# A change to a kernel

A Trainium2 kernel in raw Bass. Each change is traced through the code before it is run; then its result is given, and at the end why.

## The inputs

From the reference program:

~~~python
D_MODEL = 1024
BATCH = 1
SEQ = 512
DEPTH = 2
CHUNK = 64
HEAD_DIM = 64
NORM_EPS = 1e-6
D_FF = 2816
A_HEADS = 4
A_LEFT_CHUNKS = 8
A_REL_PAST = 128
A_REL_SIZE = CHUNK + A_REL_PAST
B_HEADS = 4
B_CONV = 4
C_Q_HEADS = 8
C_KV_HEADS = 2
C_WINDOW = 128
C_WINDOW_CHUNKS = C_WINDOW // CHUNK
ROPE_THETA = 10000.0
N_BRANCH = 3
N_ADA = 9
A_W = A_HEADS * HEAD_DIM
B_W = B_HEADS * HEAD_DIM
C_QW = C_Q_HEADS * HEAD_DIM
C_KVW = C_KV_HEADS * HEAD_DIM
IN_SIZES = (A_W, A_W, A_W, 3 * B_W, B_W, B_HEADS, B_HEADS, C_QW, C_KVW, C_KVW, N_BRANCH * D_MODEL)
IN_TOTAL = 3 * A_W + 4 * B_W + 2 * B_HEADS + C_QW + 2 * C_KVW + N_BRANCH * D_MODEL
F32 = jnp.float32
kernel_name = 'hybrid_chunk_causal_encoder_block'
_drawn_inputs = setup_inputs
def setup_inputs(seed: int = 0) -> dict:
    key = jax.random.key(seed)
    ks = jax.random.split(key, 24)
    def nrm(k, shape, scale):
        return jax.random.normal(k, shape, jnp.float32) * scale
    def gain(k, shape):
        return 1.0 + 0.05 * jax.random.normal(k, shape, jnp.float32)
    dt = jnp.exp(jax.random.uniform(ks[12], (DEPTH, B_HEADS), jnp.float32, math.log(1e-3), math.log(1e-1)))
    return {
        'x': nrm(ks[0], (BATCH, SEQ, D_MODEL), 1.0),
        'c': nrm(ks[1], (BATCH, D_MODEL), 1.0),
        'ada_w': nrm(ks[2], (DEPTH, D_MODEL, N_ADA * D_MODEL), 0.5 * D_MODEL ** -0.5),
        'ada_b': nrm(ks[3], (DEPTH, N_ADA * D_MODEL), 0.1),
        'ffn1_norm_g': gain(ks[4], (DEPTH, D_MODEL)),
        'ffn1_w_in': nrm(ks[5], (DEPTH, D_MODEL, 2 * D_FF), D_MODEL ** -0.5),
        'ffn1_w_out': nrm(ks[6], (DEPTH, D_FF, D_MODEL), D_FF ** -0.5),
        'mix_norm_g': gain(ks[7], (DEPTH, D_MODEL)),
        'mix_w_in': nrm(ks[8], (DEPTH, D_MODEL, IN_TOTAL), D_MODEL ** -0.5),
        'a_rel_bias': nrm(ks[9], (DEPTH, A_HEADS, A_REL_SIZE), 0.5),
        'b_conv_w': nrm(ks[10], (DEPTH, B_CONV, 3 * B_W), B_CONV ** -0.5),
        'b_a_log': jnp.log(jax.random.uniform(ks[11], (DEPTH, B_HEADS), jnp.float32, 1.0, 16.0)),
        'b_dt_bias': dt + jnp.log(-jnp.expm1(-dt)),
        'b_norm_g': gain(ks[13], (DEPTH, HEAD_DIM)),
        'c_sinks': nrm(ks[14], (DEPTH, C_Q_HEADS), 1.0),
        'w_up_a': nrm(ks[15], (DEPTH, A_W, D_MODEL), A_W ** -0.5),
        'w_up_b': nrm(ks[16], (DEPTH, B_W, D_MODEL), B_W ** -0.5),
        'w_up_c': nrm(ks[17], (DEPTH, C_QW, D_MODEL), C_QW ** -0.5),
        'mix_w_out': nrm(ks[18], (DEPTH, D_MODEL, D_MODEL), D_MODEL ** -0.5),
        'ffn2_norm_g': gain(ks[19], (DEPTH, D_MODEL)),
        'ffn2_w_in': nrm(ks[20], (DEPTH, D_MODEL, 2 * D_FF), D_MODEL ** -0.5),
        'ffn2_w_out': nrm(ks[21], (DEPTH, D_FF, D_MODEL), D_FF ** -0.5),
        'final_norm_g': gain(ks[22], (D_MODEL,)),
    }
def setup_inputs(seed=0):
    import zlib
    import numpy as np
    out = dict(_drawn_inputs(seed))
    spreads = {}
    factors = {'ffn1_norm_g': 5.019,
     'mix_norm_g': 3.318,
     'a_rel_bias': 3.478,
     'b_norm_g': 6.765,
     'c_sinks': 46.651,
     'ffn2_norm_g': 5.062}
    for name, (base, spread) in spreads.items():
        noise = np.random.default_rng([zlib.crc32(name.encode()), seed]).standard_normal(out[name].shape)
        drawn = base * np.exp(spread * noise) if base else spread * noise
        out[name] = jnp.asarray(drawn.astype(out[name].dtype))
    for name, factor in factors.items():
        out[name] = (out[name] * factor).astype(out[name].dtype)
    return out
~~~

## The kernel

This version passes the check below. Parts that the changes do not touch are left out, as marked.

~~~python
from contextlib import ExitStack
import numpy as np
import concourse.bass as bass
from concourse import mybir
F32 = mybir.dt.float32
F32R = mybir.dt.float32r
ALU = mybir.AluOpType
ACT = mybir.ActivationFunctionType
AX = mybir.AxisListType
P = 128
D_MODEL, SEQ, DEPTH = 1024, 512, 2
CHUNK, HEAD = 64, 64
D_FF = 2816
EPS = 1e-6
KD = D_MODEL // P
TT = SEQ // P
NCH = SEQ // CHUNK
# ... lines 18 to 20 left out
ADA_LOTS = KD
# ... lines 22 to 39 left out
    def __init__(self, sem, per_layer, credit=0):
        self.sem, self.per_layer, self.credit = sem, per_layer, credit
    def at(self, layer, n):
        return layer * self.per_layer + (n + self.credit)
def encoder_kernel(nc, a, out):
    ctx = ExitStack()
    with ctx:
        base = [16512]
        def place(name, shape, dt, at=None):
            size = 4 * int(np.prod(shape[1:]))
            size = (size + 31) // 32 * 32
            off = base[0] if at is None else at
            if at is None:
                base[0] += size
            return nc.alloc_sbuf_tensor_at(name, shape, dt, offset=off)
        A0 = base[0]
        base[0] += 65536
        x = place("x", [P, KD, SEQ], F32)
        uh = place("uh", [P, KD, SEQ], F32R)
        ul = place("ul", [P, KD, SEQ], F32R)
# ... lines 60 to 64 left out
        ada_raw = place("ada_raw", [P, 2, KD * P], F32)
        ada_sum = place("ada_sum", [P, 6 * 24], F32)
        mod = place("mod", [P, 16], F32)
        gate_sum = place("gate_sum", [P, KD], F32)
        cond = place("cond", [P, KD * P], F32)
        ada_b = place("ada_b", [P, 6 * 24], F32)
# ... lines 71 to 76 stand in the diff
        eps = place("eps", [P, 2], F32)
        tri = place("tri", [P, P], F32)
        same_chunk = place("same_chunk", [P, P], F32)
        tri_c = place("tri_c", [P, CHUNK], F32)
        later_c = place("later_c", [P, CHUNK], F32)
        ident_c = place("ident_c", [P, CHUNK], F32)
        level_mask = place("level_mask", [P, LEVELS, CHUNK], F32)
        rot = place("rot", [P, P], F32)
        cos = place("cos", [P, SEQ], F32)
        sin = place("sin", [P, SEQ], F32)
# ... lines 87 to 96 left out
        mx = place("mx", [P, 64], F32)
        egl = place("egl", [P, TT, 2, 2], F32)
        root_tok = place("root_tok", [P, TT], F32)
        rstd_tok = place("rstd_tok", [P, TT], F32)
        ab_T = place("ab_T", [8, SEQ], F32)
        warm = place("warm", [P, 2], F32)
        gate_hold = place("gate_hold", [P, SEQ], F32)
        ssq = place("ssq", [P, SEQ], F32)
        sq = place("sq", [P, 2, SEQ], F32)
        h32 = place("h32", [P, 2, SEQ], F32, A0 + 57344)
        silu_s = place("silu_s", [P, 2, SEQ], F32, A0 + 61440)
        hh = place("hh", [P, KMAX, SEQ], F32R, A0)
        hl = place("hl", [P, KMAX, SEQ], F32R, A0 + KMAX * 2048)
        t_buf = place("t_buf", [P, 4, SEQ], F32, A0 + 49152)
        ada0 = place("ada0", [P, 16, KD * P], F32, A0)
        oh = place("oh", [P, KD, SEQ], F32R, A0)
        ol = place("ol", [P, KD, SEQ], F32R, A0 + 16384)
        W0 = A0 + 32768
        bp = place("bp", [P, 8, SEQ], F32, W0)
# ... lines 116 to 118 left out
        wT = place("wT", [P, 2, SEQ], F32, A0)
# ... lines 120 to 122 left out
        Tm = place("Tm", [P, 8, CHUNK], F32, A0 + 26624)
        Um = place("Um", [P, 8, CHUNK], F32, A0 + 28672)
        Ym = place("Ym", [P, 8, CHUNK], F32, A0 + 30720)
        cT = place("cT", [P, 8, CHUNK], F32, A0 + 20480)
        eg = place("eg", [P, 2, 2, P], F32, A0 + 22528)
        pc = place("pc", [P, 6, SEQ], F32, W0)
# ... lines 129 to 134 stand in the diff
        sco = place("sco", [P, 8, 2 * P], F32, W0 + 16384)
        pT = place("pT", [P, TT, SEQ], F32, W0 + 24576)
        up_m = place("up_m", [P, 5, SEQ], F32, W0 + 12288)
        assert base[0] <= 229368, base[0]
        PS = ctx.enter_context(nc.psum_tensor("PS", [P, 8, SEQ], F32))
        gates_dram = nc.dram_tensor("gates_dram", (24, P, SEQ), F32, kind="Internal").ap()
        def sig(name, per_layer=0, credit=0):
            return Signal(ctx.enter_context(nc.semaphore(name)), per_layer, credit)
        arrived = [sig(f"arrived{j}", 16 * UNITS // RAW) for j in range(RAW)]
        hi_ready = sig("hi_ready", UNITS, RAW)
        lo_ready = sig("lo_ready", UNITS, RAW)
        unit_done = sig("unit_done", UNITS, 2)
        consts_in = sig("consts_in")
        tables_in = sig("tables_in")
# ... lines 149 to 155 stand in the diff
        mod_done = sig("mod_done", 3)
        gate_sum_done = sig("gate_sum_done", 3)
        gate_mods_done = sig("gate_mods_done", 3)
        mods_done = sig("mods_done", 3)
        bias_masked = sig("bias_masked", 1)
        norm_mm = sig("norm_mm", 3)
        rstd_mm = sig("rstd_mm", 3)
        root_done = sig("root_done", 3)
        rstd_done = sig("rstd_done", 3)
        t_done = sig("t_done", 24)
        uh_done = sig("uh_done", 24)
        ul_done = sig("ul_done", 24)
# ... lines 168 to 172 left out
        sq_done = sig("sq_done", 24)
        ssq_done = sig("ssq_done", 18)
# ... lines 175 to 251 left out
        out_done = [sig(f"out_done{j}") for j in range(2)]
        block = ctx.enter_context(nc.Block())
        def out_index(l, sub, half, d):
            return (0, 16, 24)[sub] + (8 * half if sub != 1 else 0) + d
        @block.sync
        def _(e):
            e.dma_start(cond[:, :], a["c"].broadcast_to([P, KD * P])).then_inc(cond_in.sem, 16)
# ... lines 259 to 273 stand in the diff
                e.wait_ge(lo_ready.sem, n)
                e.dma_start(raw[:, j, 0:K * P], src).then_inc(arrived[j].sem, 16)
            for l in range(DEPTH):
# ... lines 277 to 283 stand in the diff
                        with e.Fori(0, 2) as i:
                            for j in range(4):
                                load(l, m0 + i, j, a[f"{name}_out{half}"][l * 8 + 4 * i + j], F)
                        m0 += 2
                ffn(0, "ffn1")
                e.wait_ge(x_done.sem, x_done.at(l, 0))
                e.dma_start(ab_raw[:, :, :], a["w_ab"][l]).then_inc(layer_in.sem, 16)
# ... lines 291 to 294 left out
                with e.Fori(0, 11) as i:
                    for j in range(4):
                        load(l, MIX // RAW + i, j, a["mix_in"][l * 44 + 4 * i + j], KD)
                with e.Fori(0, 2) as i:
                    for j in range(4):
                        load(l, U_UP // RAW + i, j, a["mix_up"][l * 8 + 4 * i + j], KD)
                with e.Fori(0, 2) as i:
                    for j in range(4):
                        load(l, U_OUT // RAW + i, j, a["mix_out"][l * 8 + 4 * i + j], KD)
                ffn(2 * SUB, "ffn2")
            for d in range(KD):
                e.wait_ge(out_ready.sem, d + 1)
                e.dma_start(out[:, d, :], x[:, d, :]).then_inc(out_done[d % 2].sem, 16)
            for j in range(2):
# ... lines 309 to 319 stand in the diff
                           (ident_c, "ident_c"), (rot, "rot"), (cos, "cos"),
                           (sin, "sin"), (c_mask, "c_mask"), (a_mask, "a_mask")):
                e.dma_start(t[:, :], a[src]).then_inc(tables_in.sem, 16)
            e.dma_start(level_mask[:, :, :], a["level_mask"]).then_inc(tables_in.sem, 16)
            def load_unit(l, i, j, u):
                e.wait_ge(ada_step.sem, l * ADA_LAYER + 2 * i + (j + ADA_FIRST - 1))
                e.dma_start(ada_raw[:, j, :], a["ada_w"][u]).then_inc(ada_in[j].sem, 16)
            for l in range(DEPTH):
                with e.Fori(0, ADA_MAIN // 2) as i:
                    for j in range(2):
                        load_unit(l, i, j, l * ADA_LAYER + 2 * i + (ADA_FIRST + j))
                with e.Fori(ADA_MAIN // 2, ADA_LAYER // 2) as i:
# ... lines 332 to 334 left out
        def _(e):
            e.wait_ge(consts_in.sem, 16 * 6)
# ... lines 337 to 348 left out
            def first_pair(l, n, banks, there):
                e.wait_ge(lo_ready.sem, n + (2 + RAW))
                for k in range(KD):
                    there(k)
                    for j in range(2):
                        for w, v in ((wh, uh), (wh, ul), (wl, uh)):
                            mm = e.matmul(PS[:, banks[j], :], w[:, j, k * P:(k + 1) * P], v[:, k, :],
                                          start=(k == 0 and w is wh and v is uh), stop=(k == KD - 1 and w is wl))
                        if k == KD - 1:
                            mm.then_inc(unit_done.sem, 1)
            def settle():
                e.sem_inc(settled.sem, 1)
            def norm(l, s):
                e.wait_ge(ssq_done.sem, ssq_done.at(l, 6 * (s + 1)))
                for t in range(TT):
                    e.matmul(PS[:, 6, t:t + 1], ssq[:, t * P:(t + 1) * P], ones_mean[:, 0:1],
                             start=t == 0, stop=False)
                e.wait_ge(sq_done.sem, sq_done.at(l, 8 * (s + 1)))
                for t in range(TT):
                    mm = e.matmul(PS[:, 6, t:t + 1], sq[:, 1, t * P:(t + 1) * P], ones_mean[:, 0:1],
                                  start=False, stop=t == TT - 1)
                mm.then_inc(norm_mm.sem, 1)
                e.wait_ge(rstd_done.sem, rstd_done.at(l, s + 1))
                for t in range(TT):
                    mm = e.matmul(PS[:, 6, t * P:(t + 1) * P], rstd_tok[:, t:t + 1].broadcast_to([P, P]), ident[:, :],
                                  start=True, stop=True)
                mm.then_inc(rstd_mm.sem, 1)
            def ffn(l, s, first):
                base_f = 22 * (s // 2)
                n0 = first
                for half, F in enumerate(F_HALF):
                    def in_unit(i, j):
                        n = l * UNITS + 4 * i + (n0 + j)
                        f = l * 44 + 2 * i + (base_f + F_HALF[0] * half + j // 2)
                        e.wait_ge((h_done if j % 2 else silu_done).sem, f + 1)
                        unit(l, n, j, KD, (0, 2, 1, 3)[j], uh, ul)
                    if half == 0:
                        e.wait_ge(h_done.sem, h_done.at(l, base_f - 1))
                        first_pair(l, l * UNITS + n0, (0, 2),
                                   lambda k: e.wait_ge(ul_done.sem, ul_done.at(l, 8 * s + k + 1)))
                        in_unit(0, 2)
                        in_unit(0, 3)
                    with e.Fori(1 - half, F // 2) as i:
                        for j in range(4):
                            in_unit(i, j)
                    n0 += 2 * F
                    fs = base_f + (F_HALF[0] if half == 0 else 22)
                    with e.Fori(0, 2) as i:
                        for j in range(4):
                            n = l * UNITS + 4 * i + (n0 + j)
                            e.wait_ge(x_done.sem, l * 40 + 4 * i + (out_index(l, s, half, j) + 1))
                            def h_there(k):
                                if k >= F - 2:
                                    e.wait_ge(hl_done.sem, hl_done.at(l, fs - (F - 1 - k)))
                            unit(l, n, j, F, 4 + j % 2, hh, hl, h_there if j == 0 else None)
                    n0 += 8
            def mixing(l):
                def proj(m):
                    e.wait_ge(in_done.sem, l * 44 + (m + 1))
                    unit(l, l * UNITS + (MIX + m), m, KD, m % 4, uh, ul)
                at_quarter = [0]
                def gates(quarters):
                    for _ in range(quarters):
# ... lines 412 to 419 left out
                        unit(l, l * UNITS + (MIX + m), m, KD, gate_bank(g), uh, ul,
                             ks=range(2 * part, 2 * part + 2))
                def proj_a(i, ks=range(KD)):
                    if ks[0] == 0:
                        e.wait_ge(in_done.sem, in_done.at(l, M_A + i))
                    unit(l, l * UNITS + (MIX + M_A + i), M_A + i, KD, 7, uh, ul, ks=ks)
                e.wait_ge(in_done.sem, l * 44 + 2)
                first_pair(l, l * UNITS + MIX, (0, 1), lambda k: e.wait_ge(ul_done.sem, ul_done.at(l, 8 + k + 1)))
# ... lines 428 to 430 left out
                for k in range(KD):
                    for v, w in ((uh, ab_hi), (ul, ab_hi), (uh, ab_lo)):
                        mm = e.matmul(PS[0:8, 6, :], w[:, k, :], v[:, k, :],
                                      start=(k == 0 and v is uh and w is ab_hi), stop=(k == KD - 1 and w is ab_lo))
                mm.then_inc(ab_mm.sem, 1)
                for i in range(4):
                    proj(9 + i)
                    if i == 0:
                        e.wait_ge(tables_in.sem, 16 * 11)
                        e.wait_ge(ab_copied.sem, ab_copied.at(l, 1))
                        for t in range(TT):
                            mm = e.transpose(PS[:, 6, 8 * t:8 * t + 8], ab_T[:, t * P:(t + 1) * P], ident[0:8, 0:8])
# ... lines 443 to 446 left out
                    e.matmul(PS[:, 4 + i % 2, :], same_chunk[:, :], sq[:, i % 2, :], start=True, stop=True)\
# ... lines 448 to 503 left out
                def by_token(t):
# ... lines 505 to 508 left out
                    for y in range(4):
                        mm = e.transpose(PS[:, 4, y * P:(y + 1) * P], bp[:, 2 + y, t * P:(t + 1) * P], ident[:, :])
# ... lines 511 to 742 left out
        def steps(e, l, first, count, K, nxt, split, use, but_last=False):
# ... lines 744 to 762 left out
        def _(e):
            def split(l, m0, i, j, K):
                e.wait_ge(arrived[j].sem, l * (16 * UNITS // RAW) + 16 * i + 16 * (m0 + 1))
                e.wait_ge(unit_done.sem, l * UNITS + 4 * i + (4 * m0 + j + 1))
                e.activation(wh[:, j % 2, 0:K * P], raw[:, j, 0:K * P], ACT.Copy).then_inc(hi_ready.sem, 1)
            def multiplied(l, n, i=0):
                e.wait_ge(unit_done.sem, l * UNITS + 4 * i + (n + 3))
            def square(l, s, d):
                if d >= 3:
                    e.wait_ge(ssq_done.sem, ssq_done.at(l, 6 * (s + 1) + d - 2))
                e.activation(ssq[:, :] if d == 0 else sq[:, d % 2, :], x[:, d, :], ACT.Square).then_inc(sq_done.sem, 1)
# ... lines 774 to 777 left out
            def root(l, s):
                e.wait_ge(norm_mm.sem, norm_mm.at(l, s + 1))
                e.activation(root_tok[:, :], PS[:, 6, 0:TT], ACT.Sqrt, bias=eps[:, 0:1]).then_inc(root_done.sem, 1)
            def norm(l, s, n):
                root(l, s)
                splits(l, s, n)
                e.wait_ge(mods_done.sem, mods_done.at(l, s + 1))
                for k in range(KD):
                    e.wait_ge(t_done.sem, t_done.at(l, 8 * s + k + 1))
                    e.activation(uh[:, k, :], t_buf[:, k % 4, :], ACT.Identity, bias=mod[:, k:k + 1])\
                        .then_inc(uh_done.sem, 1)
            def ffn(l, s, first, last):
                base_f = 22 * (s // 2)
                for half, F in enumerate(F_HALF):
# ... lines 792 to 804 left out
                    def use_out(i, j):
                        if half == 1:
                            d = 4 * i + j
                            if d == 1:
                                e.activation(warm[:, 0:1], eps[:, 0:1], ACT.Sqrt)
                            e.wait_ge(x_done.sem, x_done.at(l, out_index(l, s, half, d) + 1))
                            square(l, s, d)
                    steps(e, l, first, 8, F, KD if half == 0 or not last else None, split, use_out, half == 1)
                    first += 8
            def mixing(l):
                e.wait_ge(layer_in.sem, layer_in.at(l, 80))
                e.activation(ab_hi[:, :, :], ab_raw[:, :, :], ACT.Copy).then_inc(ab_hi_done.sem, 1)
                def ahead(n):
                    split(l, (n + 2) // 4, 0, (n + 2) % 4, KD)
# ... lines 819 to 826 left out
                def gate_step(g):
# ... lines 828 to 833 left out
                    hold = (gate_hold, ssq)[g % 2]
# ... lines 835 to 839 left out
                def ab_nonlinear():
# ... lines 841 to 843 left out
                    e.activation(sc[:, 96:112], sc[:, 80:96], ACT.Exp, scale=-1.0).then_inc(ab_a.sem, 1)
                    e.activation(sc[:, 224:228], small[:, 4:8], ACT.Exp).then_inc(ab_a.sem, 1)
                    e.wait_ge(ab_a.sem, ab_a.at(l, 2))
                    e.activation(sc[:, 112:128], sc[:, 96:112], ACT.Ln, bias=eps[:, 1:2]).then_inc(ab_a.sem, 1)
# ... lines 848 to 850 left out
                for m in range(14):
# ... lines 852 to 854 left out
                    if 1 <= m <= 6:
                        e.wait_ge(conv_done.sem, conv_done.at(l, m))
                        e.activation(bp[:, m - 1, :], t_buf[:, (m - 1) % 2, :], ACT.Silu).then_inc(conv_silu.sem, 1)
                    if 8 <= m <= 11:
# ... lines 859 to 862 left out
                        e.activation(sq[:, i % 2, :], bp[:, i, :], ACT.Square).then_inc(l2_sq.sem, 1)
                    if 9 <= m <= 12:
# ... lines 865 to 868 left out
                        e.activation(h32[:, i % 2, :], PS[:, 4 + i % 2, :], ACT.Sqrt, bias=eps[:, 0:1])\
# ... lines 870 to 908 left out
                for i in range(2):
                    e.activation(sq[:, i, :], bp[:, 4 + i, :], ACT.Square).then_inc(on_sq.sem, 1)
                for i in range(2):
                    e.wait_ge(on_mm.sem, on_mm.at(l, i + 1))
                    e.activation(h32[:, i, :], PS[:, 4 + i, :], ACT.Sqrt, scale=1.0 / HEAD, bias=eps[:, 0:1])\
# ... lines 914 to 923 left out
                for t in range(TT):
                    lo = 0 if t else P
                    e.wait_ge(negmax_done.sem, negmax_done.at(l, t + 1))
                    for h in range(8):
                        e.activation(sco[:, h, lo:256], sco[:, h, lo:256], ACT.Exp, bias=mx[:, 16 + h:17 + h],
# ... lines 929 to 964 left out
                for t in range(TT):
                    w = (t + 1) * P
                    e.wait_ge(negmax_done.sem, negmax_done.at(l, 4 + t + 1))
                    for h in range(4):
                        sh = sco[:, 2 * h:2 * h + 2, :].rearrange("p a n -> p (a n)")
                        last = e.activation(sh[:, 0:w], sh[:, 0:w], ACT.Exp, bias=mx[:, 16 + h:17 + h],
# ... lines 971 to 991 left out
                for d in range(KD):
# ... lines 993 to 999 left out
                    e.activation(uh[:, d, :], up_m[:, 3 + d % 2, :], ACT.Copy).then_inc(mh_done.sem, 1)
                for d in range(KD):
                    if d < KD - 1:
                        ahead(U_OUT + d)
                    if d == 1:
                        e.activation(warm[:, 0:1], eps[:, 0:1], ACT.Sqrt)
                    e.wait_ge(x_done.sem, x_done.at(l, out_index(l, 1, 0, d) + 1))
                    square(l, 1, d)
# ... lines 1008 to 1019 stand in the diff
                norm(l, 2, 2 * SUB)
                ffn(l, 2, 2 * SUB, True)
            root(DEPTH, 0)
        @block.vector
        def _(e):
            TTo, TS, STT = e.tensor_tensor, e.tensor_scalar, e.scalar_tensor_tensor
            def split(l, m0, i, j, K):
                e.wait_ge(hi_ready.sem, l * UNITS + 4 * i + (4 * m0 + j + 1 + RAW))
                TTo(wl[:, j % 2, 0:K * P], raw[:, j, 0:K * P], wh[:, j % 2, 0:K * P], ALU.subtract)\
                    .then_inc(lo_ready.sem, 1)
            def multiplied(l, n, i=0):
                e.wait_ge(unit_done.sem, l * UNITS + 4 * i + (n + 3))
            def add_square(l, s, d):
                if d == 0 or d == KD - 1:
                    return
                e.wait_ge(sq_done.sem, sq_done.at(l, 8 * (s + 1) + d + 1))
                if d >= 2:
                    e.wait_ge(ssq_done.sem, ssq_done.at(l, 6 * (s + 1) + d - 1))
                TTo(ssq[:, :], ssq[:, :], sq[:, d % 2, :], ALU.add).then_inc(ssq_done.sem, 1)
            def inverse_root(l, s):
                e.wait_ge(root_done.sem, root_done.at(l, s + 1))
                e.reciprocal(rstd_tok[:, :], root_tok[:, :]).then_inc(rstd_done.sem, 1)
            def norm(l, s, n):
                e.wait_ge(ada_step.sem, ada_step.at(l, (0, 32, 56)[s]))
                q, v = bass.ds(l * 3 + s, 1), bass.ds(l * 72 + 24 * s, 16)
                TTo(mod[:, :], ada_sum[:, v], ada_b[:, v], ALU.add).then_inc(mod_done.sem, 1)
                e.wait_ge(mod_done.sem, mod_done.at(l, s + 1))
                STT(out=scale_eff[:, :], in0=mod[:, 8:16], scalar=1.0,
                    in1=norm_g[:, q, :].rearrange("p a n -> p (a n)"), op0=ALU.add, op1=ALU.mult)\
                    .then_inc(mods_done.sem, 1)
                e.wait_ge(mods_done.sem, mods_done.at(l, s + 1))
                inverse_root(l, s)
                if s == 0:
                    split(l, n // 4, 0, 0, KD)
                split(l, n // 4, 0, 1, KD)
                e.wait_ge(rstd_mm.sem, rstd_mm.at(l, s + 1))
                def scaled(k):
                    if k >= 4:
                        e.wait_ge(ul_done.sem, ul_done.at(l, 8 * s + k - 3))
                    STT(out=t_buf[:, k % 4, :], in0=x[:, k, :], scalar=scale_eff[:, k:k + 1], in1=PS[:, 6, :],
                        op0=ALU.mult, op1=ALU.mult).then_inc(t_done.sem, 1)
                scaled(0)
                scaled(1)
                for k in range(KD):
                    e.wait_ge(uh_done.sem, uh_done.at(l, 8 * s + k + 1))
                    STT(out=ul[:, k, :], in0=t_buf[:, k % 4, :], scalar=mod[:, k:k + 1], in1=uh[:, k, :],
                        op0=ALU.add, op1=ALU.subtract).then_inc(ul_done.sem, 1)
                    if k + 2 < KD:
                        scaled(k + 2)
            def ada_unit(l, pair, j, u):
                e.wait_ge(ada_in[j].sem, l * (16 * ADA_LAYER // 2) + 16 * pair + 16)
                STT(out=ada_raw[:, j, :], in0=ada_raw[:, j, :], scalar=1.0, in1=cond[:, :], op0=ALU.mult, op1=ALU.mult,
                    accum_out=ada_sum[:, bass.ds(u, 1)]).then_inc(ada_step.sem, 1)
# ... lines 1073 to 1076 left out
            def gate_mods(l, s):
                e.wait_ge(ada_step.sem, ada_step.at(l, (8, 32, 56)[s]))
                v = bass.ds(l * 72 + (24 * s + 16), KD)
                TTo(gate_sum[:, :], ada_sum[:, v], ada_b[:, v], ALU.add).then_inc(gate_sum_done.sem, 1)
                e.wait_ge(gate_sum_done.sem, gate_sum_done.at(l, s + 1))
                TS(gate_eff[:, :], gate_sum[:, :], 1.0 if s == 1 else 0.5, None, ALU.mult)\
                    .then_inc(gate_mods_done.sem, 1)
                e.wait_ge(gate_mods_done.sem, gate_mods_done.at(l, s + 1))
            def residual(l, s, half, d, bank):
                STT(out=x[:, d, :], in0=PS[:, bank, :], scalar=gate_eff[:, d:d + 1], in1=x[:, d, :],
                    op0=ALU.mult, op1=ALU.add).then_inc(x_done.sem, 1)
            def ffn(l, s, first, last):
                base_f = 22 * (s // 2)
                for half, F in enumerate(F_HALF):
                    f0 = base_f + F_HALF[0] * half
                    def use_in(i, j):
# ... lines 1093 to 1095 left out
                        multiplied(l, first + j, i)
                        e.wait_ge(silu_done.sem, f + 3)
                        TTo(h32[:, j // 2, :], silu_s[:, j // 2, :], PS[:, 2 + j // 2, :], ALU.mult)\
# ... lines 1099 to 1101 left out
                        TTo(hl[:, slot, :].rearrange("p a n -> p (a n)"), h32[:, j // 2, :],
                            hh[:, slot, :].rearrange("p a n -> p (a n)"), ALU.subtract).then_inc(hl_done.sem, 1)
                        if s == 0:
                            for b in range(2):
                                ada_main(l, 2 * i + (j // 2 + 16 * half), b)
                        elif half == 0:
                            ada_next(l, i + ADA_MAIN // 2, j // 2)
                    steps(e, l, first, 2 * F, KD, F, split, use_in)
                    first += 2 * F
                    if half == 0:
                        gate_mods(l, s)
                    def use_out(i, j):
                        multiplied(l, first + j, i)
                        residual(l, s, half, 4 * i + j, 4 + j % 2)
                        if half == 1:
                            add_square(l, s, 4 * i + j)
                        if s == 0 and (half == 0 or i == 0):
                            ada_main(l, 2 * i + (j // 2 + 12 + 14 * half), j % 2)
                        elif s == 2 and half == 0 and j % 2:
                            ada_next(l, i + (ADA_MAIN // 2 + 6), j // 2)
                    steps(e, l, first, 8, F, KD if half == 0 or not last else None, split, use_out, half == 1)
                    first += 8
            def mixing(l):
                def ahead(n):
                    split(l, (n + 2) // 4, 0, (n + 2) % 4, KD)
                def ab_decay():
                    e.wait_ge(ab_a.sem, ab_a.at(l, 4))
                    STT(out=sc[:, 192:208], in0=sc[:, 64:80], scalar=0.0, in1=sc[:, 112:128], op0=ALU.max, op1=ALU.add)\
                        .then_inc(ab_v.sem, 1)
                    e.wait_ge(ab_v.sem, ab_v.at(l, 3))
                    STT(out=by_t(0), in0=by_t(192), scalar=-1.0,
                        in1=sc[:, 224:228].unsqueeze(1).broadcast_to([P, TT, 4]), op0=ALU.mult, op1=ALU.mult)\
# ... lines 1134 to 1136 left out
                TTo(ab_lo[:, :, :], ab_raw[:, :, :], ab_hi[:, :, :], ALU.subtract).then_inc(ab_lo_done.sem, 1)
                by_t = lambda c: sc[:, c:c + 16].rearrange("p (t s) -> p t s", t=TT)
                for m in range(14):
                    if m >= 10:
# ... lines 1141 to 1144 left out
                        STT(out=bp[:, i, :], in0=bp[:, i, :], scalar=HEAD ** -0.5 if i < 2 else 1.0,
                            in1=h32[:, i % 2, :], op0=ALU.mult, op1=ALU.mult).then_inc(qk_done.sem, 1)
                    if m == 13:
# ... lines 1148 to 1151 left out
                        TTo(sc[:, 208:224], sc[:, 144:160], sc[:, 128:144], ALU.subtract).then_inc(ab_v.sem, 1)
                    ahead(MIX + m)
                    if m < 6:
# ... lines 1155 to 1157 left out
                        y, v = t_buf[:, m % 2, :], bp[:, m, :]
                        TS(y, v, conv_w[:, m, 3:4], None, ALU.mult).then_inc(conv_step.sem, 1)
                        for back in (1, 2, 3):
                            e.wait_ge(conv_step.sem, conv_step.at(l, 3 * m + back))
                            STT(out=y[:, back:], in0=v[:, :SEQ - back], scalar=conv_w[:, m, 3 - back:4 - back],
                                in1=y[:, back:], op0=ALU.mult, op1=ALU.add)\
                                .then_inc((conv_step if back < 3 else conv_done).sem, 1)
                    if m == 6:
                        TTo(a_bias[:, :, :], a_bias[:, :, :], a_mask[:, :].unsqueeze(1).broadcast_to([P, 4, 2 * P]),
                            ALU.add).then_inc(bias_masked.sem, 1)
# ... lines 1168 to 1170 left out
                    if m == 9:
# ... lines 1172 to 1174 left out
                        TTo(by_t(64), sc[:, 32:64].rearrange("p (t s) -> p t s", t=TT)[:, :, 0:4],
                            small[:, 0:4].unsqueeze(1).broadcast_to([P, TT, 4]), ALU.add).then_inc(ab_v.sem, 1)
                gate_mods(l, 1)
                e.wait_ge(ab_a.sem, ab_a.at(l, 7))
                TTo(sc[:, 192:208], sc[:, 16:32], sc[:, 176:192], ALU.mult).then_inc(ab_v.sem, 1)
# ... lines 1180 to 1186 left out
                def differences(q):
                    e.wait_ge(gcb_mm.sem, gcb_mm.at(l, q + 1))
                    TTo(lT[q][:, :, :], ps8(4 if q else 5), sc[:, 128 + 8 * q:136 + 8 * q].unsqueeze(2)
                        .broadcast_to([P, 8, CHUNK]), ALU.subtract).then_inc(diff_done.sem, 1)
                def products(q, x2, dst):
                    for par in range(2):
                        last = TTo(dst[:, :, 2 * par:2 * par + 2, :],
                                   PS[:, 2 + par, 256 * x2:256 * x2 + 256].rearrange("p (t a n) -> p t a n", t=2, a=2),
                                   tiles(dcy)[:, :, 2 * par:2 * par + 2, :], ALU.mult)
# ... lines 1196 to 1200 left out
                def lower(q):
# ... lines 1202 to 1204 left out
                    TTo(lT[q][:, :, :], lT[q][:, :, :], ps8(4 if q else 6), ALU.mult).then_inc(lt_done.sem, 1)
                def decayed_q(q):
# ... lines 1207 to 1210 left out
                    TTo(v, v, eg[:, :, :, :], ALU.mult).then_inc(qe_done.sem, 1)
                def tokens(t):
# ... lines 1213 to 1215 left out
                    TTo(slots(v_beta[:, tp, :, :]), heads(PS[:, 4, 256:512]), per_head(16 + 4 * t), ALU.mult)
                    TTo(slots(k_beta[:, tp, :, :]), heads(PS[:, 4, 0:256]), per_head(192 + 4 * t), ALU.mult)
                    TTo(slots(k_dec[:, t, :, :]), heads(PS[:, 4, 0:256]), per_head(160 + 4 * t), ALU.mult)\
                        .then_inc(tok_done.sem, 1)
                def rope(i):
                    e.wait_ge(rot_mm.sem, rot_mm.at(l, i + 1))
                    TTo(sq[:, i % 2, :], PS[:, 2 + i // 4, :], sin[:, :], ALU.mult).then_inc(rot_step.sem, 1)
                    TTo(ct[i][:, :], ct[i][:, :], cos[:, :], ALU.mult).then_inc(rot_step.sem, 1)
                    e.wait_ge(rot_step.sem, rot_step.at(l, 2 * i + 2))
                    TTo(ct[i][:, :], ct[i][:, :], sq[:, i % 2, :], ALU.add).then_inc(rope_done.sem, 1)
# ... lines 1226 to 1229 left out
                for q in range(PAIRS):
                    e.wait_ge(lt_done.sem, lt_done.at(l, q + 1))
                    def blocks(lv):
# ... lines 1233 to 1237 left out
                        TTo(cT[:, :, :], lT[q][:, :, :], by_s(level_mask[:, lv, :]), ALU.mult).then_inc(ct_done.sem, 1)
# ... lines 1239 to 1242 left out
                    TTo(Um[:, :, :], by_s(ident_c[:, :]), cT[:, :, :], ALU.subtract).then_inc(u_done.sem, 1)
                    for lv in range(LEVELS):
                        g = LEVELS * q + lv
                        if lv == 0:
                            e.wait_ge(y_mm.sem, y_mm.at(l, g + 1))
                            TTo(Tm[:, :, :], by_s(ident_c[:, :]), ps8(7), ALU.subtract).then_inc(tm_done.sem, 1)
# ... lines 1249 to 1253 left out
                        if lv >= 1:
                            e.wait_ge(z_mm.sem, z_mm.at(l, 5 * q + lv))
                            if lv < LEVELS - 1:
                                TTo(Tm[:, :, :], Tm[:, :, :], ps8(7), ALU.subtract).then_inc(tm_done.sem, 1)
                            e.wait_ge(u_done.sem, u_done.at(l, g))
                            TTo(Um[:, :, :], Um[:, :, :], ps8(6), ALU.subtract).then_inc(u_done.sem, 1)
# ... lines 1260 to 1274 left out
                for n in range(NCH):
                    t, pb = n // 2, 64 * (n % 2)
                    e.wait_ge(ws_mm.sem, ws_mm.at(l, n + 1))
                    for par in range(2):
                        v = u_val[pb:pb + 64, t, 2 * par:2 * par + 2, :]
                        last = TTo(v, v, PS[pb:pb + 64, 2 + par, 0:2 * HEAD].rearrange("p (a n) -> p a n", a=2),
                                   ALU.subtract)
# ... lines 1282 to 1285 left out
                    for pair in range(2):
                        last = STT(out=st[:, n + 1, pair, :], in0=st[:, n, pair, :], scalar=egl[:, t, pair, n % 2:n % 2 + 1],
                                   in1=PS[:, 4 + n % 2, pair * HEAD:(pair + 1) * HEAD], op0=ALU.mult, op1=ALU.add)
# ... lines 1289 to 1292 left out
                def normalised(i):
# ... lines 1294 to 1296 left out
                    STT(out=bp[:, 4 + i, :], in0=bp[:, 4 + i, :], scalar=small[:, 8:9], in1=h32[:, i, :],
                        op0=ALU.mult, op1=ALU.mult).then_inc(on_step.sem, 1)
                    e.wait_ge(on_step.sem, on_step.at(l, 3 * i + 2))
                    e.wait_ge(on_silu.sem, on_silu.at(l, i + 1))
                    TTo(bp[:, 4 + i, :], bp[:, 4 + i, :], bp[:, 6 + i, :], ALU.mult).then_inc(on_step.sem, 1)
                def normalised_lo(i):
                    e.wait_ge(ob_hi.sem, ob_hi.at(l, i + 1))
                    TTo(ol[:, 2 + i, :], bp[:, 4 + i, :], oh[:, 2 + i, :], ALU.subtract).then_inc(ob_lo.sem, 1)
                def scaled_scores_c(t):
# ... lines 1306 to 1309 left out
                    STT(out=sco[:, :, lo:256], in0=PS[:, 0:4, :].rearrange("p b (c n) -> p (b c) n", c=2)[:, :, lo:256],
                        scalar=HEAD ** -0.5, in1=c_mask[:, :].unsqueeze(1).broadcast_to([P, 8, 2 * P])[:, :, lo:256],
                        op0=ALU.mult, op1=ALU.add).then_inc(bias_done.sem, 1)
# ... lines 1313 to 1317 left out
                    TS(mx[:, 16:24], mx[:, 8:16], -1.0, None, ALU.mult).then_inc(negmax_done.sem, 1)
                    TTo(mx[:, 24:32], small[:, 16:24], mx[:, 8:16], ALU.subtract).then_inc(s_step.sem, 1)
                def probs_c(t):
                    lo = 0 if t else P
                    e.wait_ge(exp_done.sem, exp_done.at(l, t + 1))
                    TTo(mx[:, 48:56], mx[:, 32:40], mx[:, 40:48], ALU.add).then_inc(s_step.sem, 1)
# ... lines 1324 to 1326 left out
                    TTo(sco[:, :, lo:256], sco[:, :, lo:256],
                        mx[:, 56:64].unsqueeze(2).broadcast_to([P, 8, 2 * P])[:, :, lo:256], ALU.mult)\
                        .then_inc(prob_done.sem, 1)
                def output_lo_c(t):
                    e.wait_ge(o_hi.sem, o_hi.at(l, t + 1))
                    TTo(ol[:, 4:8, t * P:(t + 1) * P], PS[:, 6, :].rearrange("p (a n) -> p a n", a=4),
                        oh[:, 4:8, t * P:(t + 1) * P], ALU.subtract).then_inc(o_lo.sem, 1)
# ... lines 1334 to 1350 left out
                def scaled_scores_a(t):
# ... lines 1352 to 1354 left out
                    if near:
                        for h in range(4):
                            TS(sA[:, h, 0:near], PS[:, h, 0:near], HEAD ** -0.5, a_far[:, h:h + 1], ALU.mult, ALU.add)
                    STT(out=sA[:, :, near:w], in0=PS[:, 0:4, near:w], scalar=HEAD ** -0.5,
                        in1=a_bias[:, :, 256 - (w - near):256], op0=ALU.mult, op1=ALU.add).then_inc(bias_done.sem, 1)
# ... lines 1360 to 1362 left out
                    TS(mx[:, 16:20], mx[:, 0:4], -1.0, None, ALU.mult).then_inc(negmax_done.sem, 1)
                def probs_a(t):
# ... lines 1365 to 1368 left out
                    TTo(sA[:, :, 0:w], sA[:, :, 0:w], mx[:, 56:60].unsqueeze(2).broadcast_to([P, 4, w]), ALU.mult)\
                        .then_inc(prob_done.sem, 1)
                def output_lo_a(t):
                    e.wait_ge(o_hi.sem, o_hi.at(l, 4 + t + 1))
                    TTo(ol[:, 0:2, t * P:(t + 1) * P], PS[:, 6, 0:256].rearrange("p (a n) -> p a n", a=2),
                        oh[:, 0:2, t * P:(t + 1) * P], ALU.subtract).then_inc(o_lo.sem, 1)
# ... lines 1375 to 1383 left out
                def merged_lo(d):
                    e.wait_ge(mh_done.sem, mh_done.at(l, d + 1))
                    TTo(ul[:, d, :], up_m[:, 3 + d % 2, :], uh[:, d, :], ALU.subtract).then_inc(ml_done.sem, 1)
                for d in range(KD):
# ... lines 1388 to 1392 left out
                    for b in range(3):
                        last = TTo(up_m[:, b, :], g_in[d % 2][b][:, :], PS[:, 3 * (d % 2) + b, :], ALU.mult)
# ... lines 1395 to 1397 left out
                    TTo(up_m[:, 0, :], up_m[:, 0, :], up_m[:, 1, :], ALU.add).then_inc(merge_step.sem, 1)
# ... lines 1399 to 1401 left out
                    TTo(up_m[:, 3 + d % 2, :], up_m[:, 0, :], up_m[:, 2, :], ALU.add).then_inc(merge_step.sem, 1)
# ... lines 1403 to 1405 left out
                for d in range(KD):
                    n = U_OUT + d
                    if d < KD - 1:
                        ahead(n)
                    multiplied(l, n)
                    residual(l, 1, 0, d, 6 + d % 2)
# ... lines 1412 to 1426 stand in the diff
                norm(l, 2, 2 * SUB)
                ffn(l, 2, 2 * SUB, True)
            inverse_root(DEPTH, 0)
            e.wait_ge(rstd_mm.sem, 3 * DEPTH + 1)
            for d in range(KD):
                STT(out=x[:, d, :], in0=x[:, d, :], scalar=final_g[:, d:d + 1], in1=PS[:, 6, :],
                    op0=ALU.mult, op1=ALU.mult).then_inc(out_ready.sem, 1)
def _units(w, cols):
    L, K, _ = w.shape
# ... lines 1436 to 1440 left out
def _layout(i):
# ... lines 1442 to 1445 left out
    o["x"] = _cols(i["x"].reshape(SEQ, D_MODEL)).transpose(0, 2, 1)
    o["c"] = i["c"].reshape(1, D_MODEL)
    o["ada_w"] = np.ascontiguousarray(i["ada_w"].transpose(0, 2, 1)).reshape(-1, P, D_MODEL)
    o["ada_b"] = _cols(i["ada_b"].reshape(6 * 3 * D_MODEL))
    o["norm_g"] = _cols(np.stack([i["ffn1_norm_g"], i["mix_norm_g"], i["ffn2_norm_g"]], 1).reshape(6, D_MODEL))
    o["final_g"] = _cols(i["final_norm_g"])
    F = D_FF // P
    pairs = np.stack([np.arange(D_FF).reshape(F, P), D_FF + np.arange(D_FF).reshape(F, P)], 1).reshape(-1)
    for n in ("ffn1", "ffn2"):
        o[n + "_in"] = _units(i[n + "_w_in"], pairs)
# ... lines 1456 to 1484 left out
    o["ident"] = np.eye(P, dtype=f32)
    o["ones_mean"] = np.full((P, P), 1.0 / D_MODEL, f32)
    o["eps"] = np.stack([np.full(P, EPS, f32), np.ones(P, f32)], 1)
# ... lines 1488 to 1500 left out
    ang = np.arange(SEQ, dtype=f32)[None, :] * inv[:, None].astype(f32)
# ... lines 1502 to 1507 left out
def kernel(**inputs):
# ... lines 1509 to 1515 left out
    out = nc.dram_tensor("out_dram", (P, KD, SEQ), F32, kind="ExternalOutput").ap()
# ... lines 1517 to 1519 left out
    return np.ascontiguousarray(got.transpose(2, 1, 0)).reshape(1, SEQ, D_MODEL)
~~~

## The check

Each version is built for the chip and then run in the instruction-level simulator with its race detector on. The run must end, and the outputs must be finite and agree with the reference within bounds. A version can fail by a data race, a semaphore race, a deadlock, NaN or inf, wrong values, a read of memory that it has not written, or a refusal by the build. The simulator fills memory that was never written with NaN and refuses most reads of bytes that still belong to an earlier tile.

## Change 1, to the kernel above

~~~diff
--- before.py
+++ after.py
@@ -71,6 +71,7 @@
         norm_g = place("norm_g", [P, 6, KD], F32)
         final_g = place("final_g", [P, KD], F32)
         scale_eff = place("scale_eff", [P, KD], F32)
+        scale_0 = place("scale_0", [P, KD], F32)
         gate_eff = place("gate_eff", [P, KD], F32)
         ident = place("ident", [P, P], F32)
         ones_mean = place("ones_mean", [P, P], F32)
@@ -129,6 +130,7 @@
         tails = [RAW0 + j * KMAX * 512 + 4096 for j in range(4)] + [WH0 + j * KMAX * 512 + 4096 for j in range(4)]
         ct = [place(f"ct{j}", [P, SEQ], F32, tails[j]) for j in range(6)]
         g_in = [[place(f"g_in{q}{b}", [P, SEQ], F32, tails[3 * q + b]) for b in range(3)] for q in range(2)]
+        xn = [place(f"xn{d}", [P, SEQ], F32, tails[d]) for d in range(KD)]
         lT = [place("lT0", [P, 8, CHUNK], F32, A0 + 24576), place("lT1", [P, 8, CHUNK], F32, tails[6])]
         dcy = place("dcy", [P, 8, CHUNK], F32, tails[7])
         v_tok = place("v_tok", [P, TT, 2 * P], F32, W0 + 12288)
@@ -149,7 +151,9 @@
         cond_in = sig("cond_in")
         cond_done = sig("cond_done")
         layer_in = sig("layer_in", 16 * 5)
-        x_in = sig("x_in")
+        x_in = [sig(f"x_in{j}") for j in range(KD // 2)]
+        xn_done = sig("xn_done")
+        first_mods = sig("first_mods")
         ada0_in = [sig(f"ada0_in{j}") for j in range(ADA_LOTS)]
         ada_in = [sig(f"ada_in{j}") for j in range(2)]
         ada_step = sig("ada_step", ADA_LAYER, ADA_FIRST)
@@ -259,15 +263,11 @@
             def ada_lot(lot):
                 for v in (lot, KD + lot):
                     e.dma_start(ada0[:, v, :], a["ada_w"][v]).then_inc(ada0_in[lot].sem, 16)
-            ada_lot(0)
-            ada_lot(1)
-            e.dma_start(x[:, :, :], a["x"]).then_inc(x_in.sem, 16)
-            for t, src in ((ident, "ident"), (ones_mean, "ones_mean"), (eps, "eps"), (final_g, "final_g"),
-                           (ada_b, "ada_b")):
+            for t, src in ((ones_mean, "ones_mean"), (eps, "eps"), (ident, "ident"), (final_g, "final_g"), (ada_b, "ada_b")):
                 e.dma_start(t[:, :], a[src]).then_inc(consts_in.sem, 16)
             e.dma_start(norm_g[:, :, :], a["norm_g"]).then_inc(consts_in.sem, 16)
-            for lot in range(2, ADA_LOTS):
-                ada_lot(lot)
+            for j in range(KD // 2):
+                e.dma_start(x[:, 2 * j:2 * j + 2, :], a["x"][:, 2 * j:2 * j + 2, :]).then_inc(x_in[j].sem, 16)
             def load(l, m, j, src, K):
                 n = l * UNITS + (4 * m + j + 1)
                 e.wait_ge(hi_ready.sem, n)
@@ -277,7 +277,16 @@
                 def ffn(first, name):
                     m0 = first // RAW
                     for half, F in enumerate(F_HALF):
-                        with e.Fori(0, F // 2) as i:
+                        start = l == 0 and first == 0 and half == 0
+                        if start:
+                            for j in range(4):
+                                if j < 2:
+                                    ada_lot(j)
+                                else:
+                                    for lot in range(3 * j - 4, 3 * j - 1):
+                                        ada_lot(lot)
+                                load(0, 0, j, a[name + "_in"][j], KD)
+                        with e.Fori(1 if start else 0, F // 2) as i:
                             for j in range(4):
                                 load(l, m0 + i, j, a[name + "_in"][l * 44 + F_HALF[0] * 2 * half + 4 * i + j], KD)
                         m0 += F // 2
@@ -309,11 +318,6 @@
                 e.wait_ge(out_done[j].sem, 16 * KD // 2)
         @block.gpsimd
         def _(e):
-            for d in range(1, KD - 1):
-                e.wait_ge(sq_done.sem, d + 1)
-                if d >= 2:
-                    e.wait_ge(ssq_done.sem, d - 1)
-                e.tensor_tensor(ssq[:, :], ssq[:, :], sq[:, d % 2, :], ALU.add).then_inc(ssq_done.sem, 1)
             for lot in range(ADA_LOTS):
                 e.wait_ge(ada0_in[lot].sem, 32)
             for t, src in ((tri, "tri"), (same_chunk, "same_chunk"), (tri_c, "tri_c"), (later_c, "later_c"),
@@ -1008,12 +1012,36 @@
             e.wait_ge(cond_in.sem, 16)
             e.activation(cond[:, :], cond[:, :], ACT.Silu).then_inc(cond_done.sem, 1)
             e.sem_inc(hi_ready.sem, RAW)
-            e.wait_ge(x_in.sem, 16)
             for d in range(KD):
+                e.wait_ge(x_in[d // 2].sem, 16)
                 square(0, -1, d)
             e.wait_ge(consts_in.sem, 16 * 6)
+            root(0, 0)
+            def first_row(k):
+                e.wait_ge(ada_step.sem, 2 * k + 2)
+                e.activation(mod[:, k:k + 1], ada_sum[:, k:k + 1], ACT.Identity, bias=ada_b[:, k:k + 1])\
+                    .then_inc(first_mods.sem, 1)
+                e.wait_ge(mod_done.sem, 1)
+                e.activation(scale_eff[:, k:k + 1], ada_sum[:, KD + k:KD + k + 1], ACT.Identity,
+                             scale=norm_g[:, 0, k:k + 1], bias=scale_0[:, k:k + 1]).then_inc(first_mods.sem, 1)
+                e.wait_ge(first_mods.sem, 2 * k + 2)
+                e.wait_ge(xn_done.sem, k + 1)
+                if k >= 4:
+                    e.wait_ge(ul_done.sem, k - 3)
+                e.activation(uh[:, k, :], xn[k][:, :], ACT.Identity, scale=scale_eff[:, k:k + 1], bias=mod[:, k:k + 1])\
+                    .then_inc(uh_done.sem, 1)
+                e.activation(t_buf[:, k % 4, :], xn[k][:, :], ACT.Identity, scale=scale_eff[:, k:k + 1],
+                             bias=mod[:, k:k + 1]).then_inc(t_done.sem, 1)
+            first_row(0)
+            split(0, 0, 0, 0, KD)
+            first_row(1)
+            split(0, 0, 0, 1, KD)
+            for k in range(2, KD):
+                first_row(k)
+            e.sem_inc(mods_done.sem, 1)
             for l in range(DEPTH):
-                norm(l, 0, 0)
+                if l:
+                    norm(l, 0, 0)
                 ffn(l, 0, 0, False)
                 norm(l, 1, SUB)
                 mixing(l)
@@ -1412,15 +1440,35 @@
                     add_square(l, 1, d)
             for s in (lo_ready, unit_done, silu_done, h_done, x_done, in_done, mg_used):
                 e.sem_inc(s.sem, s.credit)
+            for d in range(KD):
+                add_square(0, -1, d)
+            e.wait_ge(consts_in.sem, 16 * 6)
+            STT(out=scale_0[:, :], in0=ada_b[:, KD:2 * KD], scalar=1.0, in1=norm_g[:, 0, :], op0=ALU.add, op1=ALU.mult)\
+                .then_inc(mod_done.sem, 1)
+            inverse_root(0, 0)
+            e.wait_ge(rstd_mm.sem, 1)
+            for d in range(KD):
+                TTo(xn[d][:, :], x[:, d, :], PS[:, 6, :], ALU.mult).then_inc(xn_done.sem, 1)
             e.wait_ge(cond_done.sem, 1)
-            for lot in range(ADA_LOTS):
-                e.wait_ge(ada0_in[lot].sem, 32)
-                for v in (lot, KD + lot):
+            def first_lot(k):
+                e.wait_ge(ada0_in[k].sem, 32)
+                for v in (k, KD + k):
                     STT(out=ada0[:, v, :], in0=ada0[:, v, :], scalar=1.0, in1=cond[:, :], op0=ALU.mult,
                         op1=ALU.mult, accum_out=ada_sum[:, v:v + 1]).then_inc(ada_step.sem, 1)
-            e.wait_ge(consts_in.sem, 16 * 6)
+            def first_lo(k):
+                e.wait_ge(uh_done.sem, k + 1)
+                e.wait_ge(t_done.sem, k + 1)
+                TTo(ul[:, k, :], t_buf[:, k % 4, :], uh[:, k, :], ALU.subtract).then_inc(ul_done.sem, 1)
+            first_lot(0)
+            for k in range(1, KD):
+                first_lot(k)
+                first_lo(k - 1)
+                if k <= 2:
+                    split(0, 0, 0, k - 1, KD)
+            first_lo(KD - 1)
             for l in range(DEPTH):
-                norm(l, 0, 0)
+                if l:
+                    norm(l, 0, 0)
                 ffn(l, 0, 0, False)
                 norm(l, 1, SUB)
                 mixing(l)
~~~

### Trace

1. The diff in order.
- `scale_0`, `[P, KD]`, adds 32 bytes per partition.
- `xn[0..7]`, 2048 bytes each, is placed at `tails[0..7]`.
- `x_in` becomes four semaphores; `xn_done` and `first_mods` are new.
- Sync: constants go first, then `x` in four pieces. The `ada_lot` calls move among the first four weight loads, and the first `Fori` starts at 1.
- GpSimd loses the additions into `ssq`.
- Scalar: `square` waits per pair of `x`, then `root(0, 0)`, then `first_row(0..7)` with two splits between rows, then a bare increment of `mods_done`. `norm(0, 0, 0)` is skipped.
- Vector: `add_square(0, -1, d)`, `scale_0`, `inverse_root`, `xn`, then `first_lot` interleaved with `first_lo` and two splits. `norm(0, 0, 0)` is skipped.

2. `x` loads. `x_in[d // 2]` reaches 16 from one DMA, and `square(0, -1, d)` waits for that pair. Vector reads `x` in `xn` after `rstd_mm >= 1`, which follows `norm_mm`, which follows all eight squares, hence all four pieces. Six DMAs still increment `consts_in`, five from the tuple and one for `norm_g`, so `16 * 6` remains the full count. Closed.

3. Sum of squares. For d = 0 and 7 `add_square` returns; for d = 1..6 it waits `sq_done >= d + 1` and, from d = 2, `ssq_done >= d - 1`. That gives six increments, the same count and order the GpSimd loop gave, and the tensor engine's `ssq_done.at(0, 6)` with layer -1 folded into s is met. `square` at d = 3 waits `ssq_done >= 1`, so `sq[:, 1]` has been read before it is rewritten.

4. `xn` against the weight buffers. Do eight 2048-byte tiles fit in the tails? `hl` lies at `A0 + KMAX * 2048` and `t_buf` at 49152 after both, which suggests KMAX = 12: a slot is 6144 bytes, and its tail from 4096 is 2048 bytes. The first loads and splits use `0:KD * P`, 4096 bytes, so they stop at the tail. The first load with K = F comes after `2 * F` units and waits for `hi_ready` counts that scalar produces only after all its rows have read `xn`. Closed.

5. Counts for the first rows. `first_row(k)` waits `ada_step >= 2k + 2`; `first_lot(k)` gives two per lot from zero, so lot k ends at 2k + 2. `mod_done` is raised once for `scale_0`, and `norm(0, 1)` expects 2 after its own. `first_mods` gets two per row, and `xn_done` reaches k + 1. The `uh_done`, `t_done` and `ul_done` totals are 8, as a normal norm leaves them. `mods_done` ends at 1. No mismatch.

6. Can the interleaving deadlock? Vector runs lot 0, lot 1, `first_lo(0)`, split 0, lot 2, `first_lo(1)`, split 1, and so on. `first_lo(0)` needs row 0, which needs lot 0 only. Scalar's split 0 comes after row 0 and waits `arrived[0] >= 16`. That load needs `hi_ready >= 1` and `lo_ready >= 1`; both are credited before the rows. Row 4 needs `ada_step >= 10` and `ul_done >= 1`, both earlier on the vector queue. Row 7 needs lot 7 and `ul_done >= 4`, also earlier. Nothing circular.

7. Buffers that the early rows write while the ada lots are still in flight. `ada0` is `[P, 16, KD * P]` at A0: 4096 bytes per slot, 65536 bytes in all. `t_buf` is `[P, 4, SEQ]` at A0 + 49152, ending at 57344. 49152 / 4096 = 12, so `t_buf` slots 0 and 1 are the two halves of `ada0[:, 12]`, and slots 2 and 3 are those of `ada0[:, 13]`. Lot 4 loads v = 4 and 12; lot 5 loads v = 5 and 13. Does anything order lots 4 and 5 before the rows' writes?

8. Row 0 ends in `e.activation(t_buf[:, k % 4, :], xn[k][:, :], ...)`, writing A0 + 49152 to 51200. Its waits are `ada_step >= 2` (lot 0 only), `mod_done`, `first_mods >= 2` and `xn_done >= 1`; earlier on scalar stand `cond_in`, `x_in`, `ssq_done`, `consts_in` and `norm_mm`. None is `ada0_in[4]`. Before the change vector waited for all eight lots, before the first `norm` wrote `t_buf`; that block is gone.

9. The other side: sync issues lots 2, 3 and 4 at j = 2, after `load(0, 0, 1)` has waited `hi_ready >= 2` and `lo_ready >= 2`, which the initial credits of 4 meet. That issue waits for nothing from row 0. The DMA into `ada0[:, 12]` and scalar's write to `t_buf[:, 0]` touch the same bytes unordered. The Trainium skill's DMA page states that landed data is known only from the full completion count, and nobody on scalar's path holds the count for lot 4. Being early on the sync queue would not help the values: row 0 would overwrite lot 4's weights before `first_lot(4)` reads them.

10. Row 1 meets the second half of `ada0[:, 12]` the same way, needing `ada_step >= 4`. Rows 2 and 3 meet `ada0[:, 13]` from lot 5, needing only lots 2 and 3. The values suffer too: vector reaches `first_lot(4)` after `first_lo(2)`, so by then rows 0 to 2 have written. If the DMA landed first, v = 12 holds normalised activations in place of weights; if it landed between row 0's write and `first_lo(0)`, `ul` is taken from weights. No schedule is right for both readers unless the lot 4 DMA happens to land between `first_lo(1)`'s read and `first_lot(4)`.

11. The rest: `uh`, `ul`, `mod` and `scale_eff` have their own places outside A0. `[P, 1]` scale and bias operands are legal for the scalar engine. Vector's `TTo` for `xn` has one PSUM input. The 32 extra bytes cannot be summed, since some placements are left out.

12. Forecast: the counts and queues close, but the first rows reuse `t_buf` while lots 4 and 5 still own those bytes. The unordered pair exists on every schedule and stands in the first milliseconds of the program, ahead of any comparison of outputs, so the race detector should report it first; wrong values would come after.

Verdict before the run: it fails with a data race (chance of passing: 4 in 100).

### Result

The version failed with a data race.

~~~text
RaceCondition: Single-core race (core 0)
WRITE(t_buf_101) without proper synchronization with prior op WRITE(ada0_102) that updates ada0_in4 to 32, but this WRITE only waited on ada0_in4 >= 0. The prior op is SDMA packets on HWDGE queue of SP (qSPDynamicHW) engines 0,1,2,3,4,5,6,7,8,9,10,11,12,13,14,15 (#22 on engine 0).
Prior Instruction I-175 :  SP DMACopy out=[dt.float32@ada0_102_set+12288:[[16384, 128], [1, 1024]]] in=[dt.float32@in_ada_w_dram_set+1572864:[[1024, 128], [1, 1024]]] queue=qSPDynamicHW mode=Copy oob_is_err=True cce_op=AluOpType.bypass single_packet=False ant_dge_precooked=True  update:S[ada0_in4]+=16
Current Instruction I-10005 : ACT Activation out=[dt.float32@t_buf_101_set:[[2048, 128], [1, 512]]] in=[dt.float32@xn0_131_set:[[512, 128], [1, 512]], dt.float32@mod_57_set:[[16, 128], [1, 1]], dt.float32@scale_eff_63_set:[[8, 128], [1, 1]], 0] func=ActivationFunctionType.Identity  update:S[t_done]++1
~~~

## Trying a fix

Steps 7 to 10 found this: ACT I-10005 is row 0 writing t_buf[:, 0] (t_buf_101), and SP I-175 loads ada0[:, 12] for ada0_in4. The staging copy must leave `A0`; `xn[k]` is already live outside it and, once uh[:, k] is made, is read only by the staging copy itself.

~~~diff
--- before.py
+++ after.py
@@ -1031,5 +1031,6 @@
                 e.activation(uh[:, k, :], xn[k][:, :], ACT.Identity, scale=scale_eff[:, k:k + 1], bias=mod[:, k:k + 1])\
                     .then_inc(uh_done.sem, 1)
-                e.activation(t_buf[:, k % 4, :], xn[k][:, :], ACT.Identity, scale=scale_eff[:, k:k + 1],
+                e.wait_ge(uh_done.sem, k + 1)
+                e.activation(xn[k][:, :], xn[k][:, :], ACT.Identity, scale=scale_eff[:, k:k + 1],
                              bias=mod[:, k:k + 1]).then_inc(t_done.sem, 1)
             first_row(0)
@@ -1459,5 +1460,5 @@
                 e.wait_ge(uh_done.sem, k + 1)
                 e.wait_ge(t_done.sem, k + 1)
-                TTo(ul[:, k, :], t_buf[:, k % 4, :], uh[:, k, :], ALU.subtract).then_inc(ul_done.sem, 1)
+                TTo(ul[:, k, :], xn[k][:, :], uh[:, k, :], ALU.subtract).then_inc(ul_done.sem, 1)
             first_lot(0)
             for k in range(1, KD):
~~~

No first row writes A0 any more, so lots 4 and 5 keep their bytes. The wait on uh_done puts the read of xn[k] before its overwrite; no count changes. The new risk is that xn now lives until first_lo(7). The first K = F load waits for a later lo_ready, and wide splits wait for unit_done, behind ul_done 8. Left-out lines remain the main uncertainty. Chance of passing: 85 in 100.

The patched version passed the check.

The run confirms that taking the rows' staging copy out of `A0` removes the race; the patched version was not run on a chip. The patch cures the fault and keeps the interleaving. It gives up the early end of `xn`, and leaves the `k >= 4` wait on `ul_done`, which no longer guards a reused slot. No run tested the new `uh_done` wait alone. A separate tile outside `A0` would do too, if space allows. The try's "must leave `A0`" is too wide: rows that wrote `t_buf` only after vector had read lots 4 and 5 would also be safe, with `first_lo` and vector's two splits moved behind those lots. That `xn` lies outside `A0` rests on `RAW0` and `WH0`, whose definitions are left out.

## Why change 1 failed

The message reports that the write waited for none of the 32 on `ada0_in4`, and the Trainium skill's DMA page gives the rule: only the full count means the data has landed. Before the change, vector's wait for every lot, and its own reads of `ada0`, stood ahead of the first write to `t_buf`.

A chip is harmed too: a DMA that lands early loses its weights to row 0 before `first_lot(4)` reads them.

The trace in hindsight. The forecast was right, for the right cause. Steps 7 to 9 decided it.

Step 3 is false in "with layer -1 folded into s": `square(0, -1, d)` passes layer 0 and s = -1; its count of six stands.

Step 12's "first milliseconds" is a guess, as no time is printed. Step 4's KMAX = 12 was inferred from offsets, since its definition is left out.

Step 10's further overlaps, row 1 with index 12 and rows 2 and 3 with index 13, are not named by the message; the patched version has none of them. Its pass also bears out steps 4 to 6 in the simulator, with `xn` read until `first_lo(7)`.

To carry over. When a change lets a later stage start before all loads of an earlier one are waited for, compute the byte ranges of every buffer placed over the load's destination, and look for a chain of waits, direct or through other engines, that brings both the load's full completion count and the last read of the loaded bytes ahead of the new write. The load's own semaphore alone would not do here, since `first_lot(4)` must still read the weights.
